# A change to a kernel

A Trainium2 kernel in raw Bass. Each change is traced through the code before it is run; then its result is given, and at the end why.

## The inputs

From the reference program:

~~~python
D_MODEL = 1024
BATCH = 1
SEQ = 256
DEPTH = 2
D_MIX = D_MODEL
HG_HEADS = 4
HG_WIDTH = D_MIX // 4
HG_HEAD_DIM = HG_WIDTH // HG_HEADS
HG_KEY_DIM = 64
HG_CHUNK = 16
LRU_WIDTH = D_MIX // 4
LRU_BLOCKS = 4
LRU_BLOCK_DIM = LRU_WIDTH // LRU_BLOCKS
CONV_WIDTH = 4
LRU_C = 8.0
DA_WIDTH = D_MIX - HG_WIDTH - LRU_WIDTH
DA_HEADS = 4
DA_HEAD_DIM = DA_WIDTH // (2 * DA_HEADS)
Q_BLOCK = 128
D_FF = 3584
N_EXPERTS = 8
TOP_K = 2
N_DENSE = (DEPTH + 1) // 2
N_MOE = DEPTH // 2
DN_ALPHA = (2.0 * DEPTH) ** 0.25
DN_BETA = (8.0 * DEPTH) ** -0.25
EPS = 1e-5
PROJ_SIZES = (HG_HEADS * HG_KEY_DIM, HG_HEADS * HG_KEY_DIM, HG_WIDTH, HG_WIDTH,
              LRU_WIDTH, LRU_WIDTH, DA_WIDTH, DA_WIDTH, DA_WIDTH)
PROJ_SPLITS = tuple(sum(PROJ_SIZES[:i + 1]) for i in range(len(PROJ_SIZES) - 1))
D_PROJ = sum(PROJ_SIZES)
kernel_name = 'hybrid_hgrn2_rglru_diffattn_moe_deepnorm'
~~~

The reference program's inputs, by name, type and shape:

~~~text
x: float32 [1, 256, 1024]
w_in: float32 [2, 1024, 3072]
w_out: float32 [2, 1024, 1024]
hg_lb_logits: float32 [2, 256]
hg_norm_g: float32 [2, 256]
lru_conv_w: float32 [2, 4, 256]
lru_conv_b: float32 [2, 256]
lru_wa: float32 [2, 4, 64, 64]
lru_ba: float32 [2, 256]
lru_wx: float32 [2, 4, 64, 64]
lru_bx: float32 [2, 256]
lru_lambda: float32 [2, 256]
da_lq1: float32 [2, 64]
da_lk1: float32 [2, 64]
da_lq2: float32 [2, 64]
da_lk2: float32 [2, 64]
da_norm_g: float32 [2, 512]
ln1_g: float32 [2, 1024]
ln1_b: float32 [2, 1024]
ln2_g: float32 [2, 1024]
ln2_b: float32 [2, 1024]
ffn_wg: float32 [1, 1024, 3584]
ffn_wu: float32 [1, 1024, 3584]
ffn_wd: float32 [1, 3584, 1024]
router_w: float32 [1, 1024, 8]
moe_wg: float32 [1, 8, 1024, 3584]
moe_wu: float32 [1, 8, 1024, 3584]
moe_wd: float32 [1, 8, 3584, 1024]
~~~

## The kernel

This version passes the check below. Parts that the changes do not touch are left out, as marked.

~~~python
import math
from contextlib import ExitStack
import concourse.bass as bass
from concourse import mybir
P = 128
SLOT_RAW = 3
SLOT_SPLIT = 3
AHEAD = 3
PIECE = 2048
FAR = -3.0e38
def decoder_trunk(nc, x, w_in, w_out, hg_lb_logits, hg_norm_g, lru_conv_w, lru_conv_b, lru_wa, lru_ba,
                  lru_wx, lru_bx, lru_lambda, da_lq1, da_lk1, da_lq2, da_lk2, da_norm_g,
# ... lines 13 to 16 left out
    _, SEQ, D = x.shape
    DEPTH = w_in.shape[0]
    TB = SEQ // P
    DC = D // P
    NCOL = w_in.shape[2] // 256
    F = ffn_wg.shape[2]
    FB = F // 512
    E = moe_wg.shape[1]
    TOP_K = 2
    HALF = P // 2
    HEAVY, OVER = 3, 5
    COLS = E + OVER
# ... lines 29 to 38 left out
    N_MIX = NCOL + len(OUT_ORDER)
    N_FFN = 6 * FB
    MIX0 = [l * (N_MIX + N_FFN) for l in range(DEPTH)]
    DENSE0 = MIX0[0] + N_MIX
    MOE0 = MIX0[1] + N_MIX
    NB = FB // 2 + 1
    ITEM0 = MOE0 + 12
    SEAM0 = ITEM0 + N_FFN - 14
    RING, ONCE = 14, 5
# ... lines 48 to 52 left out
    with ctx:
        def sb(name, shape, dt=f32, where=ctx):
            return where.enter_context(nc.sbuf_tensor(name, shape, dt))
        def sem(name):
            return ctx.enter_context(nc.semaphore(name))
        with ExitStack() as places:
            ring_t = [sb(f"raw{k}", [P, PIECE], f32, places) for k in range(SLOT_RAW + AHEAD + SLOT_SPLIT + 2)]
# ... lines 60 to 63 left out
        with ExitStack() as places:
            once_t = [sb(f"once{k}", [P, PIECE], f32, places) for k in range(ONCE)]
# ... lines 66 to 70 left out
        xres = sb("xres", [P, TB, D])
        ident = sb("ident", [P, P])
        iota_row = sb("iota_row", [P, P])
        before = sb("before", [P, P], bf16)
# ... lines 75 to 81 left out
        iota_half = sb("iota_half", [P, P])
# ... lines 83 to 87 left out
        lam_sum = sb("lam_sum", [1, 2 * DEPTH])
        lam_one = sb("lam_one", [1, DEPTH])
        lam_neg = sb("lam_neg", [P, DEPTH])
        lb = sb("lb", [P, DEPTH, 2])
        lb_rest = sb("lb_rest", [P, DEPTH, 2])
        lb_tmp = sb("lb_tmp", [P, 8])
        decay = sb("decay", [P, 2 * DEPTH])
        decay_neg = sb("decay_neg", [P, 2 * DEPTH])
# ... lines 96 to 103 stand in the diff
        rstd = sb("rstd", [P, TB])
        with ExitStack() as mixer_only:
            def mb(name, shape, dt=f32):
# ... lines 107 to 146 left out
        hid2 = [hid[:, 0:512], hid1[:, :]]
        with ExitStack() as places:
            extra_t = [sb(f"extra{k}", [P, PIECE], f32, places) for k in range(3)]
# ... lines 150 to 156 stand in the diff
        best_f = sb("best_f", [P, TB, 8])
        hot = sb("hot", [P, TOP_K, TB, E])
        gates = sb("gates", [P, 4, TB])
        routed = sb("routed", [P, TB, E], bf16)
        combine = sb("combine", [P, TB, E])
        place = sb("place", [P, TB, E])
# ... lines 163 to 166 left out
        count_sb = sb("count_sb", [P, E])
# ... lines 168 to 175 left out
        slot_gate = sb("slot_gate", [P, TB, COLS])
        slot_at = sb("slot_at", [P, TB, COLS])
# ... lines 178 to 181 left out
        gate_tok = sb("gate_tok", [P, TB])
# ... lines 183 to 185 left out
        pick = hid1[:, 0:SEQ].rearrange("p (t n) -> p t n", t=TB)
# ... lines 187 to 192 left out
        bank = [ctx.enter_context(nc.psum_tensor(f"bank{k}", [P, 512], f32)) for k in range(8)]
        full = [sem(f"full{k}") for k in range(SLOT_RAW)]
        got = [sem(f"got{k}") for k in range(RING)]
        got_once = [sem(f"got_once{k}") for k in range(ONCE)]
        hi_ready, lo_ready, used = sem("hi_ready"), sem("lo_ready"), sem("used")
        x_in = [sem(f"x_in{t}") for t in range(TB)]
        vec_in, gate_in, lam_in, norm_in, rw_in, stored = [
            sem(n) for n in "vec_in gate_in lam_in norm_in rw_in stored".split()]
        consts, consts2, lam_taken, vecT_done, vec_done, lam_exp, lam_done, lamB_done, lx_blank = [
            sem(n) for n in "consts consts2 lam_taken vecT_done vec_done lam_exp lam_done lamB_done lx_blank".split()]
        early_done, x_ready, xT_done, xT_hi_ready, xT_lo_ready, norm_used = [
            sem(n) for n in "early_done x_ready xT_done xT_hi_ready xT_lo_ready norm_used".split()]
        taken, f_ready, logf_done, qk_ready, rel_done, exp_done, side_done, level_done, level_taken = [
            sem(n) for n in ("taken f_ready logf_done qk_ready rel_done exp_done side_done "
                             "level_done level_taken").split()]
        xc_ready, gates_done, act_lru, tanh_done, root_in, root_done, gelu_in, gelu_sig, lru_out, lru_hi = [
            sem(n) for n in ("xc_ready gates_done act_lru tanh_done root_in root_done gelu_in gelu_sig "
                             "lru_out lru_hi").split()]
        score_done, score_taken, max_done, prob_done, ratio_done, w_done, wT_done, wT_taken = [
            sem(n) for n in "score_done score_taken max_done prob_done ratio_done w_done wT_done wT_taken".split()]
        hpv_done, hsq_done, hms_done, hstd_done, hgate_done, hout_done, hT_done, hT_hi_ready, mix_lo = [
            sem(n) for n in "hpv_done hsq_done hms_done hstd_done hgate_done hout_done hT_done hT_hi_ready mix_lo".split()]
        dpv_done, dsq_done, dms_done, dstd_done, dout_done, dT_done, dT_hi_ready = [
# ... lines 216 to 223 stand in the diff
            sem(n) for n in ("m_pick m_pickT m_pick_out m_slot m_gath m_xg_tok m_xgT m_xg_hi m_xg_lo "
                             "m_back m_acc").split()]
        m_silu, m_h, m_T, m_T_hi, m_T_lo, m_y_full, m_y_half = [
            sem(n) for n in "m_silu m_h m_T m_T_hi m_T_lo m_y_full m_y_half".split()]
        dve_step, act_step, pool_step = sem("dve_step"), sem("act_step"), sem("pool_step")
        def ring(c, turns=0):
            return c % SLOT_RAW, c % SLOT_SPLIT, 16 * (c // SLOT_RAW + 1) + 16 * (TURN // SLOT_RAW) * turns, c + TURN * turns
        actT = [t[:, :].rearrange("p (c t) -> p c t", c=DC) for t in (actT_hi, actT_lo)]
        xg_hi, xg_lo = actT_lo[:, 0:DC * P], actT_lo[:, DC * P:2 * DC * P]
        hT_hi, hT_lo = mixT_lo[:, 0:8 * P], mixT_lo[:, 8 * P:16 * P]
        xg = [t.rearrange("p (c t) -> p c t", c=DC) for t in (xg_hi, xg_lo)]
        hT = [t.rearrange("p (c t) -> p c t", c=8) for t in (hT_hi, hT_lo)]
        places = [SLOT_RAW + k for k in range(AHEAD)] + [(MOE0 + k) % SLOT_RAW for k in range(SLOT_RAW)] + [
            SLOT_RAW + AHEAD + (MOE0 + k) % SLOT_SPLIT for k in range(SLOT_SPLIT)] + [
            SLOT_RAW + AHEAD + SLOT_SPLIT + 1, SLOT_RAW + AHEAD + SLOT_SPLIT]
        parts = part_t + w_lo + [actT_hi, mixT_hi]
        ring_w = [ring_t[k][:, :] for k in places]
# ... lines 241 to 248 stand in the diff
        def early(c, i):
            return isinstance(i, int) and i == 0 and c - MOE0 < RING
        def slot_of(c, i=None):
            return c - MOE0 if early(c, i) else (c - MOE0 - ONCE) % RING
        def landed_at(c, i):
            return 16 if early(c, i) else 16 * ((c - MOE0 - ONCE) // RING + 1) + 16 * (N_FFN // RING) * i
        SILU_AT = [SEAM0 + 4, ITEM0, ITEM0 + 12, ITEM0 + 22]
        HID_AT = [SEAM0 + 8, ITEM0 + 4, ITEM0 + 16, ITEM0 + 24]
        def at(p):
            return SEAM0 + p if p < 8 else SEAM0 + p + 2 if p < 12 else SEAM0 + p - 32 if p >= 40 else ITEM0 + p - 12
# ... lines 259 to 264 stand in the diff
            return (1, (2 * r, 2 * r + 1)) if r < 2 else (0, tuple(range(DA_HEADS)))
        in_v = w_in.rearrange("l (c p) (b n) -> l b p c n", p=P, n=256)
        out_v = w_out.rearrange("l (q c p) n -> l q p c n", p=P, c=2)
# ... lines 268 to 277 left out
        def _(sp):
            def load(c, src, turns=0, reuse=True):
                slot, _, _, n = ring(c, turns)
                if reuse:
                    sp.wait_ge(lo_ready, n - SLOT_RAW + 1)
                dst = raw[slot][:, :].rearrange("p (c n) -> p c n", c=src.shape[1])
                sp.dma_start(dst, src).then_inc(full[slot], 16)
            def load_vectors():
                rows = [(hg_lb_logits, C_LB, 4), (hg_norm_g, C_HGN, 4), (lru_conv_b, C_CB, 4), (lru_ba, C_BA, 4),
                        (lru_bx, C_BX, 4), (lru_lambda, C_LAM, 4), (da_norm_g, C_DAN, 8)]
                for v, at, n in rows:
                    sp.dma_start(vec_rows[at:at + n, :], v.rearrange("l (c p) -> (l c) p", p=P)).then_inc(vec_in, 16)
                sp.dma_start(vec_rows[C_CW:C_CW + 16, :],
                             lru_conv_w.rearrange("l j (c p) -> (l j c) p", p=P)).then_inc(vec_in, 16)
                for k, v in enumerate((da_lq1, da_lk1, da_lq2, da_lk2)):
                    sp.dma_start(lam_rows[:, k, :], v.rearrange("(a l) d -> a (l d)", a=1)).then_inc(lam_in, 16)
            def load_router():
                sp.dma_start(rw[:, :, :], router_w[0].rearrange("(c p) e -> p c e", p=P)).then_inc(rw_in, 16)
            def load_mixer(l):
                for j in range(NCOL):
                    load(MIX0[l] + j, in_v[l, ORDER[j]], reuse=MIX0[l] + j >= SLOT_RAW)
                    if l == 0 and j == 0:
                        for t in range(TB):
                            sp.dma_start(xres[:, t, :], x[0, t * P:(t + 1) * P, :]).then_inc(x_in[t], 16)
# ... lines 302 to 305 left out
                for j, q in enumerate(OUT_ORDER):
                    load(MIX0[l] + NCOL + j, out_v[l, q])
            def load_piece(c, i, src, flat=False, first=False):
                k = c - MOE0
                slot = slot_of(c, 0 if first else i)
                where, landed = ring_w[slot], got[slot]
                if not first or k >= 2 * RING + ONCE:
                    sp.wait_ge(used, c + N_FFN * i - RING + 1)
                elif k >= RING + ONCE:
# ... lines 315 to 324 stand in the diff
                    sp.wait_ge(mix_lo, 4 * DEPTH)
# ... lines 326 to 332 stand in the diff
                if b < NB - 1:
                    for q in pieces:
                        load_piece(c + q, i, moe_up_v[m][e, :, 2 * q:2 * q + 2, 1024 * b:1024 * b + 1024], first=first)
                else:
                    for q in range(2):
                        load_piece(c + q, i, moe_up_v[m][e, :, 4 * q:4 * q + 4, 1024 * b:1024 * b + 512], first=first)
            def load_down(c, e, b, i, first=False, pieces=range(4)):
                for d in pieces if b < NB - 1 else range(2):
# ... lines 341 to 350 stand in the diff
                load_up(ITEM0 + 8, 0, e, 2, i, first)
                load_up(ITEM0 + 12, 1, e, 2, i, first)
                load_down(ITEM0 + 16, e, 1, i, first)
                load_up(ITEM0 + 20, 0, e, 3, i, first)
                load_up(ITEM0 + 22, 1, e, 3, i, first)
                load_down(ITEM0 + 24, e, 2, i, first)
                if last:
                    load_down(SEAM0, e, 3, i)
            def load_seam(e, e_next, i):
                load_up(SEAM0, 0, e_next, 0, i)
                load_up(SEAM0 + 4, 1, e_next, 0, i)
                load_down(SEAM0 + 8, e, 3, i)
                load_up(SEAM0 + 10, 0, e_next, 1, i)
            load_mixer(0)
            with sp.Fori(0, FB) as fb:
                for h in range(2):
                    for m in range(2):
                        load(DENSE0 + 2 * h + m, up_v[m][2 * fb + h], fb)
                for h in range(2):
# ... lines 370 to 375 stand in the diff
            load_blocks(0, 0, False, True)
            sp.wait_ge(items_done, 1)
            n_first = sp.value_load(item_i[0:1, 0:1], min_val=1, max_val=1 + OVER)
            def expert(col):
                return sp.value_load(item_i[0:1, bass.ds(col + 1, 1)], min_val=0, max_val=E - 1)
            def next_item(col, next_col, i, last=False):
                e = expert(col)
# ... lines 383 to 393 left out
            for q in range(2 * TB):
                sp.wait_ge(x_ready, 2 * TB * (2 * DEPTH - 1) + q + 1)
                cols = slice(q % 2 * 512, (q % 2 + 1) * 512)
                sp.dma_start(out[0, q // 2 * P:(q // 2 + 1) * P, cols], xres[:, q // 2, cols]).then_inc(stored, 16)
            sp.wait_ge(stored, 16 * 2 * TB)
# ... lines 399 to 401 left out
            def step(ins):
                count[0] += 1
                ins.then_inc(pool_step, 1)
                pool.wait_ge(pool_step, count[0])
# ... lines 406 to 473 left out
        def _(pe):
            def product(o, a, b, first, last):
                pe.matmul(o, a[0], b[0], start=first, stop=False, skip_group_check=True)
                pe.matmul(o, a[1], b[0], start=False, stop=False, skip_group_check=True)
                return pe.matmul(o, a[0], b[1], start=False, stop=last, skip_group_check=True)
# ... lines 479 to 482 left out
            def keep_clock(k, times, width=512):
                for _ in range(times):
                    pe.matmul(bank[k][:, 0:width], zeros[:, :], keep[0][:, 0:width] if width > P else zeros[:, :],
                              start=True, stop=True)
            def add_zero(k, times):
                for _ in range(times):
                    pe.matmul(bank[k][:, :], zeros[:, :], keep[0][:, :], start=False, stop=False,
                              skip_group_check=True)
            def transpose_x(n):
                for q in range(2 * TB):
# ... lines 493 to 498 left out
                    else:
                        pe.wait_ge(x_ready, 2 * TB * (n - 1) + q + 1)
                    for c in range(4):
                        last = pe.transpose(bank[q][:, c * P:(c + 1) * P],
                                            xres[:, t, (4 * h + c) * P:(4 * h + c + 1) * P], ident[:, :])
                    last.then_inc(xT_done, 1)
# ... lines 505 to 510 stand in the diff
                    pe.wait_ge(taken, NCOL * l + j - 3)
                for g in range(2):
                    for c in range(DC):
                        if ORDER[j] in TOKEN_MAJOR:
                            a = [t[:, c, g * P:(g + 1) * P] for t in actT]
# ... lines 516 to 520 left out
                last.then_inc(used, 1)
# ... lines 522 to 558 left out
            def scores(l, r):
                if r == 0:
                    pe.wait_ge(taken, NCOL * l + 9)
# ... lines 562 to 581 left out
            def out_project(l, j, between=None):
# ... lines 583 to 588 left out
                last.then_inc(used, 1)
            def out_project_attention(l):
                for t in range(TB):
                    for j in (2, 3):
# ... lines 593 to 597 left out
                        if t == 1:
                            last.then_inc(used, 1)
# ... lines 600 to 618 left out
            for l in range(DEPTH):
# ... lines 620 to 622 left out
                for j in range(NCOL):
                    project(l, j)
                    if j == 0 and l == 0:
                        pe.wait_ge(vec_in, 16 * 8)
                        pe.transpose(bank[7][:, 0:N_VEC], vec_rows[:, :], ident[0:N_VEC, 0:N_VEC]).then_inc(vecT_done, 1)
# ... lines 628 to 642 left out
                pe.wait_ge(taken, NCOL * (l + 1))
# ... lines 644 to 672 left out
                for h in range(DA_HEADS):
                    for t in range(TB):
                        last = pe.transpose(bank[4 + h // 2][:, (h % 2) * SEQ + t * P:(h % 2) * SEQ + (t + 1) * P],
                                            dout[:, t, h * P:(h + 1) * P], ident[:, :])
                last.then_inc(dT_done, 1)
# ... lines 678 to 686 stand in the diff
                with pe.Fori(0, FB) as fb:
                    for k in range(4):
                        w = piece(DENSE0 + k, 256, fb)
                        for g in range(2):
                            for c in range(DC):
                                last = product(bank[k][:, g * SEQ:(g + 1) * SEQ],
                                               [t[:, c, g * P:(g + 1) * P] for t in w],
                                               [t[:, c, :] for t in actT], c == 0, c == DC - 1)
                        last.then_inc(used, 1)
                    for h in range(2):
                        w = piece(DENSE0 + 4 + h, D, fb)
                        pe.wait_ge(d_lo, 2 * fb + h + 1)
                        for t in range(TB):
                            for c in range(2):
                                for n in range(2):
                                    last = product(bank[4 + 2 * t + n][:, :],
                                                   [m[:, 2 * h + c, t * P:(t + 1) * P] for m in mixT],
                                                   [v[:, c, n * 512:(n + 1) * 512] for v in w], False, True)
# ... lines 705 to 720 stand in the diff
            pe.matmul(bank[4][:, E:2 * E], all_ones[:, :], routed[:, 0, :], start=False, stop=True)
# ... lines 722 to 728 stand in the diff
                return [t.rearrange("p (c n) -> p c n", n=width)
                        for t in (w_hi[k][:, :], ring_lo[slot_of(at(p))])]
            def whole_piece(c, width, i):
                k = once_of(c, i)
                if k is not None:
                    pe.wait_ge(got_once[k], 16)
                    return once_w[k].rearrange("p (c n) -> p c n", n=width)
                pe.wait_ge(got[slot_of(c, i)], landed_at(c, i))
                return ring_w[slot_of(c, i)].rearrange("p (c n) -> p c n", n=width)
            def up_full(f, p, m, wide=True):
                for q in range(4 if wide else 2):
# ... lines 740 to 745 left out
                    last.then_inc(used, 1)
            def up_half(c0, m, i, wide=True):
                width = 512 if wide else 256
                for q in range(4 if wide else 2):
                    w = whole_piece(c0 + q, 2 * width, i)
                    for k in range(2 if wide else 4):
                        c = 2 * q + k if wide else 4 * q + k
                        for r in range(2):
                            last = pe.matmul(bank[m][HALF * r:HALF * r + HALF, 0:width],
                                             xh[:, c % 4, HALF * (c // 4):HALF * (c // 4) + HALF],
                                             w[:, k, width * r:width * r + width], start=c == 0, stop=c == DC - 1,
                                             skip_group_check=True, tile_position=(0, HALF * r))
                    last.then_inc(used, 1)
# ... lines 759 to 768 left out
            def down_full(f, p, n, pieces=range(4), first=False):
                pe.wait_ge(m_T_lo, n)
                for d in pieces:
# ... lines 772 to 777 left out
                    last.then_inc(used, 1)
            def down_half(c, n, i, wide=True, first=False):
                pe.wait_ge(m_T_lo, n)
                for d in range(4 if wide else 2):
                    w = whole_piece(c + d, D, i)
                    r, j = (d // 2, d % 2) if wide else (d, 0)
                    for k in range(2):
                        for m in range(2):
                            last = pe.matmul(bank[4][HALF * m:HALF * m + HALF, :],
                                             hTh[:, 2 * j + k, HALF * r:HALF * r + HALF],
                                             w[:, k, m * 512:(m + 1) * 512],
                                             start=first and d + k == 0, stop=False, skip_group_check=True,
# ... lines 790 to 795 stand in the diff
                    last = pe.matmul(bank[3][:, SEQ:SEQ + 1], pick[:, t, :], gate_tok[:, t:t + 1],
                                     start=t == 0, stop=t == TB - 1)
                last.then_inc(m_pickT, 1)
            def gather_full(n):
                pe.wait_ge(m_pick, n)
                for h in range(2):
                    for t in range(TB):
                        last = pe.matmul(bank[6 + h][:, :], pick[:, t, :], xs[:, t, h * 512:(h + 1) * 512],
# ... lines 804 to 806 left out
            def gather_half(n):
                pe.wait_ge(m_pick, n)
                for t in range(TB):
                    for r in range(2):
                        last = pe.matmul(bank[6][HALF * r:HALF * r + HALF, :], pick[:, t, 0:HALF],
                                         xs[:, t, r * 512:(r + 1) * 512], start=t == 0, stop=t == TB - 1,
                                         skip_group_check=True, tile_position=(0, HALF * r))
# ... lines 814 to 955 left out
        def _(act):
            count = [0]
            def step(ins):
                count[0] += 1
                ins.then_inc(act_step, 1)
                act.wait_ge(act_step, count[0])
            def hi(c, turns=0):
                slot, k, landed, n = ring(c, turns)
                act.wait_ge(full[slot], landed)
                if c >= SLOT_SPLIT:
                    act.wait_ge(used, n - SLOT_SPLIT + 1)
                act.activation(w_hi[k][:, :], raw[slot][:, :], ACT.Copy).then_inc(hi_ready, 1)
            def xT_hi(n):
                for q in range(2 * TB):
                    act.wait_ge(xT_done, 2 * TB * n + q + 1)
                    act.activation(xT_part(0, q), bank[q][:, :].rearrange("p (c t) -> p c t", c=4),
                                   ACT.Copy).then_inc(xT_hi_ready, 1)
# ... lines 973 to 988 left out
            def take_weights(l, n):
                act.wait_ge(wT_done, 3 * l + n + 1)
                act.activation(pairT[:, :, (1, 2, 0)[n], :, :],
                               bank[(6, 7, 5)[n]][:, :].rearrange("p (g h t) -> p g h t", g=2, h=2),
                               ACT.Copy).then_inc(wT_taken, 1)
            for l in range(DEPTH):
# ... lines 995 to 999 left out
                for j in range(NCOL):
                    hi(MIX0[l] + j + 3)
                    act.wait_ge(used, MIX0[l] + j + 1)
# ... lines 1003 to 1070 left out
                    if j == 8:
                        act.wait_ge(lru_out, l + 1)
                        act.activation(mixT_hi[:, 2 * SEQ:4 * SEQ], lr[:, :], ACT.Copy).then_inc(lru_hi, 1)
# ... lines 1074 to 1082 stand in the diff
                last.then_inc(hsq_done, 1)
                act.wait_ge(hms_done, l + 1)
                act.activation(head_r[:, :], head_ms[:, :], ACT.Sqrt, bias=eps[:, :],
                               scale=1.0 / HG_DIM).then_inc(hstd_done, 1)
                hi(MIX0[l] + N_MIX - 1)
# ... lines 1088 to 1105 left out
                for h in range(DA_HEADS):
                    last = act.activation(mixT_hi[:, (4 + h) * SEQ:(5 + h) * SEQ],
                                          bank[4 + h // 2][:, (h % 2) * SEQ:(h % 2 + 1) * SEQ], ACT.Copy,
# ... lines 1109 to 1111 left out
                if l == 0:
                    hi(DENSE0)
                norm_std(2 * l, 0)
# ... lines 1115 to 1123 stand in the diff
                        act.activation(hid_sig[:, 0:512], bank[2 * h][:, :], ACT.Silu).then_inc(d_silu, 1)
                        act.wait_ge(d_h, 2 * fb + h + 1)
                        act.activation(mixT_hi[:, h * 512:(h + 1) * 512], hid2[h], ACT.Copy).then_inc(d_hi, 1)
# ... lines 1127 to 1135 left out
            act.wait_ge(x_ready, 2 * TB * (2 * DEPTH - 1))
            for t in range(TB):
                act.activation(xs[:, t, :], xres[:, t, :], ACT.Copy).then_inc(xs_done, 1)
            act.wait_ge(gap_done, 1)
            act.activation(gates[:, 0, :], gates[:, 3, :], ACT.Exp).then_inc(gap_exp, 1)
            def hi_part(f, p, i):
# ... lines 1142 to 1144 left out
                act.wait_ge(used, c + N_FFN * i - back + 1)
                act.activation(w_hi[(split_count(f, p) - 1) % SLOT_SPLIT][:, :], ring_w[slot_of(c)],
                               ACT.Copy).then_inc(hi_ready, 1)
            def silu_full(n, done, wide=True):
                act.wait_ge(used, done)
# ... lines 1150 to 1153 left out
            def silu_half(n, done, wide=True, first=False):
                act.wait_ge(used, done)
# ... lines 1156 to 1159 left out
            def turned_full(n, wide=True):
                act.wait_ge(m_T, n)
                for k in range(2 if wide else 1):
                    act.activation(hT_hi[:, k * 512:(k + 1) * 512], bank[6 + k][:, :], ACT.Copy).then_inc(m_T_hi, 1)
# ... lines 1164 to 1168 left out
            def rows_half(n):
                act.wait_ge(m_gath, n)
                act.activation(xg_tok[:, 0:512], bank[6][:, :], ACT.Copy).then_inc(m_xg_tok, 1)
            def pick_out(n):
                act.wait_ge(m_pickT, n)
                act.activation(picked_next[:, :], bank[3][:, 0:SEQ + 1], ACT.Copy).then_inc(m_pick_out, 1)
            def pick_taken(n):
                act.wait_ge(m_pick_out, n)
                act.activation(pickT[:, :], picked_next[:, 0:SEQ], ACT.Copy)
                act.activation(gate_slot[:, :], picked_next[:, SEQ:SEQ + 1], ACT.Copy).then_inc(m_slot, 1)
            def gathered_full(n):
                act.wait_ge(m_xgT, n)
                for k in range(2):
                    act.activation(xg_hi[:, k * 512:(k + 1) * 512], bank[6 + k][:, :],
                                   ACT.Copy).then_inc(m_xg_hi, 1)
            def output_full(n, done):
                act.wait_ge(used, done)
# ... lines 1186 to 1189 left out
            def output_half(n, done):
                act.wait_ge(used, done)
                act.wait_ge(m_slot, n)
                act.activation(y_tok[:, 0:512], bank[4][:, :], ACT.Copy, scale=gate_slot[:, :]).then_inc(m_y_half, 1)
# ... lines 1194 to 1286 left out
        def _(dve):
            count = [0]
            def step(ins):
                count[0] += 1
                ins.then_inc(dve_step, 1)
                dve.wait_ge(dve_step, count[0])
            def lo(c, turns=0):
                slot, k, _, n = ring(c, turns)
                dve.wait_ge(hi_ready, n + 1)
                dve.tensor_tensor(w_lo[k][:, :], raw[slot][:, :], w_hi[k][:, :].bitcast(f32),
                                  ALU.subtract).then_inc(lo_ready, 1)
            def mark(ins):
                count[0] += 1
                ins.then_inc(dve_step, 1)
                return count[0]
            def xT_lo_part(n, q):
                dve.wait_ge(xT_hi_ready, 2 * TB * n + q + 1)
                dve.tensor_tensor(xT_part(1, q), bank[q][:, :].rearrange("p (c t) -> p c t", c=4),
                                  xT_part(0, q).bitcast(f32), ALU.subtract).then_inc(xT_lo_ready, 1)
            def xT_lo(n):
                for q in range(2 * TB):
                    xT_lo_part(n, q)
            def half(t, h):
                return xres[:, t, h * 512:(h + 1) * 512]
            def norm_statistics(n, t, first=None):
# ... lines 1312 to 1314 left out
                for h in range(2):
                    if first is not None:
                        dve.wait_ge(dve_step, made[h])
                    last = mark(dve.bn_stats(stats[:, t, h, :], half(t, h)))
                dve.wait_ge(dve_step, last)
                dve.bn_aggr(mean_var[:, t, :], stats[:, t, :, :].rearrange("p a b -> p (a b)")).then_inc(var_done, 1)
            def norm_apply(n, t):
# ... lines 1322 to 1328 left out
                dve.wait_ge(dve_step, r)
                for h in range(2):
                    dve.scalar_tensor_tensor(half(t, h), half(t, h), rstd[:, t:t + 1],
                                             norm_gb[:, 1, h * 512:(h + 1) * 512], ALU.mult,
                                             ALU.add).then_inc(x_ready, 1)
            def residual_norm(n, first, early, early_count, count_used):
                dve.wait_ge(early, early_count)
                norm_statistics(n, 0, first)
                norm_apply(n, 0)
                dve.wait_ge(used, count_used)
                norm_statistics(n, 1, first)
# ... lines 1340 to 1346 stand in the diff
                v, o = [t[:, :].rearrange("p (b two h) -> p b two h", two=2, h=h) for t in (r, rel[m % 2])]
                edge = v[:, :, 0, h - 1:h].to_broadcast((P, 2 * SEQ // (2 * h), h))
                dve.tensor_tensor(o[:, :, 0, :], edge, v[:, :, 0, :], ALU.subtract)
                dve.tensor_tensor(o[:, :, 1, :], v[:, :, 1, :], edge, ALU.subtract).then_inc(rel_done, 1)
# ... lines 1351 to 1452 left out
            for l in range(DEPTH):
# ... lines 1454 to 1464 left out
                dve.wait_ge(taken, NCOL * l + 2)
# ... lines 1466 to 1469 left out
                dve.wait_ge(dve_step, last)
# ... lines 1471 to 1483 left out
                dve.wait_ge(taken, NCOL * l + 3)
                for j in range(4):
                    made = []
                    for c in range(2):
# ... lines 1488 to 1492 left out
                        else:
                            dve.wait_ge(dve_step, conv_step[c])
# ... lines 1495 to 1497 left out
                dve.wait_ge(dve_step, last)
                dve.sem_inc(xc_ready, 1)
                for m in range(1, HG_LEVELS):
                    if m == 1 and l == 0:
                        dve.wait_ge(lamB_done, 1)
                        dve.tensor_scalar(lam_neg[:, :], bank[7][:, 0:DEPTH], -1.0, None, ALU.mult).then_inc(lam_taken, 1)
# ... lines 1504 to 1508 left out
                    if m == 1:
                        dve.wait_ge(taken, NCOL * l + 4)
# ... lines 1511 to 1513 left out
                    if m == 3:
# ... lines 1515 to 1518 left out
                        dve.scalar_tensor_tensor(lt, lgelu, 1.0, lt, ALU.add, ALU.mult).then_inc(root_in, 1)
# ... lines 1520 to 1527 left out
                    if m == 6:
                        dve.wait_ge(lru_hi, l + 1)
                        s = slice(2 * SEQ, 4 * SEQ)
                        dve.tensor_tensor(mixT_lo[:, s], lr[:, :], mixT_hi[:, s].bitcast(f32),
                                          ALU.subtract).then_inc(mix_lo, 1)
# ... lines 1533 to 1571 left out
                for h in range(DA_HEADS):
                    if h % 2 == 0:
                        dve.wait_ge(dT_hi_ready, 2 * l + h // 2 + 1)
                    s = slice((4 + h) * SEQ, (5 + h) * SEQ)
                    last = dve.scalar_tensor_tensor(mixT_lo[:, s], bank[4 + h // 2][:, (h % 2) * SEQ:(h % 2 + 1) * SEQ],
                                                    da_g[:, 4 * l + h:4 * l + h + 1], mixT_hi[:, s].bitcast(f32),
                                                    ALU.mult, ALU.subtract)
                    if h % 2:
# ... lines 1580 to 1592 stand in the diff
                        dve.wait_ge(d_silu, 2 * fb + h + 1)
                        dve.tensor_tensor(hid2[h], hid_sig[:, 0:512], bank[2 * h + 1][:, :], ALU.mult).then_inc(d_h, 1)
                        dve.wait_ge(d_hi, 2 * fb + h + 1)
                        s = slice(h * 512, (h + 1) * 512)
                        dve.tensor_tensor(mixT_lo[:, s], hid2[h], mixT_hi[:, s].bitcast(f32),
                                          ALU.subtract).then_inc(d_lo, 1)
                    for k in range(2, 5):
                        lo(DENSE0 + k, fb)
                    hidden(0)
                    lo(DENSE0 + 5, fb)
                    hidden(1)
# ... lines 1604 to 1618 stand in the diff
            for k in range(TOP_K):
                last = mark(dve.tensor_tensor(hot[:, k, :, :], iota_row[:, 0:E].unsqueeze(1).to_broadcast((P, TB, E)),
# ... lines 1621 to 1626 stand in the diff
            step(dve.tensor_tensor(gates[:, 2, :], gates[:, 0, :], gates[:, 1, :], ALU.mult))
            for t in range(TB):
                last = mark(dve.tensor_scalar(combine[:, t, :], hot[:, 0, t, :], gates[:, 1, t:t + 1], None, ALU.mult))
            dve.wait_ge(dve_step, last)
# ... lines 1631 to 1642 stand in the diff
                                       size_key[:, :].unsqueeze(2).to_broadcast((P, E, E)), ALU.is_gt))
                step(dve.reduce_sum(order[:, :], above[:, :, :], axis=AX))
                mark(dve.tensor_copy(cap[:, 0:1], order[:, 0:1]))
                step(dve.tensor_scalar(cap[:, 1:E], order[:, 1:E], HEAVY + 0.5, float(HALF), ALU.is_lt, ALU.mult))
                mark(dve.tensor_scalar(low[:, :], order[:, :], HEAVY + 0.5, None, ALU.is_lt))
                step(dve.tensor_scalar(cap[:, :], cap[:, :], float(HALF), None, ALU.add))
                step(dve.tensor_tensor(excess[:, :], count_sb[:, :], cap[:, :], ALU.subtract))
# ... lines 1650 to 1653 left out
            def order_overflow():
# ... lines 1655 to 1678 left out
                dve.wait_ge(dve_step, a)
# ... lines 1680 to 1685 left out
            def order_slots():
# ... lines 1687 to 1690 left out
                dve.wait_ge(dve_step, b)
# ... lines 1692 to 1695 left out
            def lo_part(f, p):
                slot = slot_of(at(p))
                dve.wait_ge(hi_ready, split_count(f, p))
                dve.tensor_tensor(ring_lo[slot], ring_w[slot], w_hi[(split_count(f, p) - 1) % SLOT_SPLIT][:, :].bitcast(f32),
                                  ALU.subtract).then_inc(lo_ready, 1)
            def hidden_full(n, done, wide=True):
                dve.wait_ge(m_silu, n)
                dve.wait_ge(used, done)
# ... lines 1704 to 1707 left out
            def hidden_half(n, done, wide=True):
                dve.wait_ge(m_silu, n)
                dve.wait_ge(used, done)
                width = 512 if wide else 256
                dve.tensor_tensor(hid[:, 0:width], hid_sig[:, 0:width], bank[1][:, 0:width], ALU.mult).then_inc(m_h, 1)
            def turned_full(f, b, wide=True):
                for k in range(2 if wide else 1):
                    s = slice(k * 512, (k + 1) * 512)
                    dve.wait_ge(m_T_hi, 7 * f + 2 * b + k + 1)
                    last = dve.tensor_tensor(hT_lo[:, s], bank[6 + k][:, :], hT_hi[:, s].bitcast(f32), ALU.subtract)
                last.then_inc(m_T_lo, 1)
            def turned_half(n, wide=True, to=2):
                dve.wait_ge(m_T, n)
# ... lines 1721 to 1729 stand in the diff
                    dve.wait_ge(m_xg_hi, 2 * f + k + 1)
                    last = dve.tensor_tensor(xg_lo[:, s], bank[6 + k][:, :], xg_hi[:, s].bitcast(f32), ALU.subtract)
# ... lines 1732 to 1735 left out
            def accumulate(i, full):
                for q in range(2 * TB):
# ... lines 1738 to 1740 left out
                    dve.tensor_tensor(half(t, h), half(t, h), bank[4 + 2 * t + h][:, :], ALU.add).then_inc(m_acc, 1)
# ... lines 1742 to 1793 left out
            def seam_half_half(i):
                gathered_half(i + 2)
# ... lines 1796 to 1802 stand in the diff
            order_experts()
            hidden_half(1, MOE0 + 8)
# ... lines 1805 to 1853 left out
~~~

## The check

Each version is built for the chip and then run in the instruction-level simulator with its race detector on. The run must end, and the outputs must be finite and agree with the reference within bounds. A version can fail by a data race, a semaphore race, a deadlock, NaN or inf, wrong values, a read of memory that it has not written, or a refusal by the build. The simulator fills memory that was never written with NaN and refuses most reads of bytes that still belong to an earlier tile.

## Change 1, to the kernel above

~~~diff
--- before.py
+++ after.py
@@ -96,8 +96,6 @@
         soft = sb("soft", [P, 4, 2 * DEPTH])
         da_g = sb("da_g", [P, DEPTH * 4])
         rw = sb("rw", [P, DC, E])
-        rw_hi = sb("rw_hi", [P, DC, E], f32r)
-        rw_lo = sb("rw_lo", [P, DC, E], f32r)
         stats = sb("stats", [P, TB, 2, 6])
         mean_var = sb("mean_var", [P, TB, 2])
         std = sb("std", [P, TB])
@@ -150,7 +148,6 @@
         extra_part = [sb(f"extra_part{k}", [P, PIECE], f32r) for k in range(3)]
         xg_tok = sb("xg_tok", [P, D])
         picked_next = sb("picked_next", [P, SEQ + 1])
-        logitT = sb("logitT", [E, SEQ])
         logit = sb("logit", [P, TB, E])
         best = sb("best", [P, TB, 8])
         best_at = sb("best_at", [P, TB, 8], u32)
@@ -216,8 +213,8 @@
             sem(n) for n in "dpv_done dsq_done dms_done dstd_done dout_done dT_done dT_hi_ready".split()]
         soft_ready, decay_done, var_done, ln_std = [sem(n) for n in "soft_ready decay_done var_done ln_std".split()]
         d_silu, d_h, d_hi, d_lo, dense_early = [sem(n) for n in "d_silu d_h d_hi d_lo dense_early".split()]
-        rw_hi_done, rw_split, logitT_done, logitT_taken, logit_done, gap_done, gap_exp = [
-            sem(n) for n in "rw_hi_done rw_split logitT_done logitT_taken logit_done gap_done gap_exp".split()]
+        x_whole, x_whole_end, logit_done, gap_done, gap_exp, m_gate = [
+            sem(n) for n in "x_whole x_whole_end logit_done gap_done gap_exp m_gate".split()]
         routed_done, rank_done, items_done, xs_done, xs_free = [
             sem(n) for n in "routed_done rank_done items_done xs_done xs_free".split()]
         m_pick, m_pickT, m_pick_out, m_slot, m_gath, m_xg_tok, m_xgT, m_xg_hi, m_xg_lo, m_back, m_acc = [
@@ -241,8 +238,8 @@
         ring_lo = [parts[k][:, :] for k in places]
         ring_w[SLOT_RAW + AHEAD:SLOT_RAW + AHEAD] = [t[:, :] for t in extra_t]
         ring_lo[SLOT_RAW + AHEAD:SLOT_RAW + AHEAD] = [t[:, :] for t in extra_part]
-        once_w = [once_t[(MOE0 + k) % SLOT_SPLIT][:, :] for k in range(SLOT_SPLIT)] + [
-            once_t[SLOT_SPLIT][:, :], once_t[SLOT_SPLIT + 1][:, :]]
+        once_w = [once_t[SLOT_SPLIT + 1][:, :]] + [once_t[(MOE0 + k) % SLOT_SPLIT][:, :] for k in range(SLOT_SPLIT)] + [
+            once_t[SLOT_SPLIT][:, :]]
         def once_of(c, i):
             k = c - MOE0 - RING
             return k if isinstance(i, int) and i == 0 and 0 <= k < ONCE else None
@@ -259,6 +256,9 @@
         def lin(p):
             return at(p) - N_FFN if p < 12 else at(p)
         mixT = [t[:, :].rearrange("p (c t) -> p c t", c=DC) for t in (mixT_hi, mixT_lo)]
+        x_whole_t = ring_t[SLOT_RAW + AHEAD + SLOT_SPLIT][:, :].rearrange("p (c t) -> p c t", c=DC)
+        def x_whole_part(q):
+            return x_whole_t[:, 4 * (q % 2):4 * (q % 2) + 4, q // 2 * P:(q // 2 + 1) * P]
         def xT_part(k, q):
             return actT[k][:, 4 * (q % 2):4 * (q % 2) + 4, q // 2 * P:(q // 2 + 1) * P]
         def round_heads(r):
@@ -315,10 +315,10 @@
                     sp.wait_ge(used, c - RING - ONCE + 1)
                 elif k >= RING:
                     where, landed = once_w[once_of(c, i)], got_once[once_of(c, i)]
-                    if k == RING + ONCE - 1:
-                        sp.wait_ge(logitT_done, 1)
+                    if k == RING:
+                        sp.wait_ge(used, MIX0[1] + NCOL)
                     else:
-                        sp.wait_ge(used, MOE0 + min(k - RING - 2, 0))
+                        sp.wait_ge(used, MOE0 + min(k - RING - 3, 0))
                 elif AHEAD <= k < AHEAD + SLOT_RAW:
                     sp.wait_ge(lo_ready, c - AHEAD - SLOT_RAW + 1)
                 elif AHEAD + SLOT_RAW <= k < AHEAD + SLOT_RAW + 3:
@@ -326,7 +326,7 @@
                 elif AHEAD + SLOT_RAW + 3 <= k < RING - 1:
                     sp.wait_ge(used, MOE0 + min(k - RING + 3, 0))
                 elif k == RING - 1:
-                    sp.wait_ge(logitT_done, 1)
+                    sp.wait_ge(logit_done, TB)
                 dst = where if flat else where.rearrange("p (c n) -> p c n", c=src.shape[1])
                 sp.dma_start(dst, src).then_inc(landed, 16)
             def load_up(c, m, e, b, i, first=False, pieces=range(4)):
@@ -341,10 +341,10 @@
                     load_piece(c + d, i, moe_down_v[2 * FB * e + 4 * b + d], True, first)
             def load_blocks(e, i, last, first=False):
                 if first:
-                    load_up(ITEM0, 1, e, 1, i, first, (0, 2, 3))
-                    load_down(ITEM0 + 4, e, 0, i, first, (0, 1))
+                    load_up(ITEM0, 1, e, 1, i, first, (0, 3))
+                    load_down(ITEM0 + 4, e, 0, i, first, (0, 1, 2))
                     load_up(ITEM0, 1, e, 1, i, first, (1,))
-                    load_down(ITEM0 + 4, e, 0, i, first, (2, 3))
+                    load_down(ITEM0 + 4, e, 0, i, first, (3,))
                 else:
                     load_up(ITEM0, 1, e, 1, i)
                     load_down(ITEM0 + 4, e, 0, i)
@@ -370,6 +370,7 @@
                     load(DENSE0 + 4 + h, down_v[2 * fb + h], fb)
             load_router()
             load_mixer(1)
+            load_up(ITEM0, 1, 0, 1, 0, True, (2,))
             load_up(MOE0, 0, 0, 0, 0, True, (3,))
             load_up(MOE0 + 4, 1, 0, 0, 0, True)
             load_up(MOE0 + 8, 0, 0, 1, 0, True)
@@ -505,6 +506,31 @@
                 if n:
                     keep_clock(7, 6)
                 pe.wait_ge(xT_lo_ready, 2 * TB * (n + 1))
+            def route_x():
+                def turn(q):
+                    pe.wait_ge(x_ready, 2 * TB * (2 * DEPTH - 2) + q + 1)
+                    for c in range(4):
+                        last = pe.transpose(bank[q][:, c * P:(c + 1) * P],
+                                            xres[:, q // 2, (4 * (q % 2) + c) * P:(4 * (q % 2) + c + 1) * P], ident[:, :])
+                    last.then_inc(xT_done, 1)
+                def logits(t, chunks):
+                    for c in chunks:
+                        last = pe.matmul(bank[5][:, t * E:(t + 1) * E], x_whole_t[:, c, t * P:(t + 1) * P], rw[:, c, :],
+                                         start=c == 0, stop=c == DC - 1, skip_group_check=True)
+                    return last
+                turn(0)
+                turn(1)
+                keep_clock(7, 6)
+                pe.wait_ge(rw_in, 16)
+                pe.wait_ge(x_whole, 2)
+                logits(0, range(DC)).then_inc(logit_done, 1)
+                turn(2)
+                turn(3)
+                keep_clock(7, 2)
+                pe.wait_ge(x_whole, 3)
+                logits(1, range(4))
+                pe.wait_ge(x_whole_end, 1)
+                logits(1, range(4, DC)).then_inc(logit_done, 1)
             def project(l, j):
                 w = piece(MIX0[l] + j, 256)
                 if j >= 4:
@@ -678,9 +704,10 @@
                 add_zero(0, 8)
                 out_project_attention(l)
                 keep_clock(7, 8)
+                if l:
+                    route_x()
+                    continue
                 transpose_x(2 * l + 1)
-                if l:
-                    continue
                 for k in range(4):
                     pe.matmul(bank[4 + k][:, :], zeros[:, :], keep[0][:, :], start=True, stop=False,
                               skip_group_check=True)
@@ -705,16 +732,7 @@
                             if t == 0:
                                 last.then_inc(dense_early, 1)
                         last.then_inc(used, 1)
-            pe.wait_ge(rw_split, 1)
-            for c in range(DC):
-                last = product(bank[4][0:E, 0:SEQ], [rw_hi[:, c, :], rw_lo[:, c, :]], [a[:, c, :] for a in actT],
-                               c == 0, c == DC - 1)
-            last.then_inc(logitT_done, 1)
-            keep_clock(6, 6)
-            pe.wait_ge(logitT_taken, 1)
-            for t in range(TB):
-                last = pe.transpose(bank[5][:, t * E:(t + 1) * E], logitT[:, t * P:(t + 1) * P], ident[0:E, 0:E])
-            last.then_inc(logit_done, 1)
+            keep_clock(6, 5)
             pe.wait_ge(routed_done, 1)
             pe.matmul(bank[4][:, 0:E], before[:, :], routed[:, 0, :], start=True, stop=True)
             pe.matmul(bank[4][:, E:2 * E], before[:, :], routed[:, 1, :], start=True, stop=False)
@@ -722,7 +740,7 @@
             pe.matmul(bank[4][:, 2 * E:3 * E], all_ones[:, :], routed[:, 0, :], start=True, stop=False)
             pe.matmul(bank[4][:, 2 * E:3 * E], all_ones[:, :], routed[:, 1, :], start=False,
                       stop=True).then_inc(rank_done, 1)
-            keep_clock(3, 8)
+            keep_clock(3, 4)
             def split_piece(f, p, width):
                 pe.wait_ge(lo_ready, split_count(f, p))
                 k = (split_count(f, p) - 1) % SLOT_SPLIT
@@ -790,6 +808,7 @@
                                              tile_position=(0, HALF * m))
                     last.then_inc(used, 1)
             def take_pick(n):
+                pe.wait_ge(m_gate, n)
                 for t in range(TB):
                     pe.transpose(bank[3][:, t * P:(t + 1) * P], pick[:, t, :], ident[:, :])
                 for t in range(TB):
@@ -1074,9 +1093,6 @@
                     if j >= 10:
                         softmax(l, j - 10)
                 softmax(l, 2)
-                if l == DEPTH - 1:
-                    act.wait_ge(rw_in, 16)
-                    act.activation(rw_hi[:, :, :], rw[:, :, :], ACT.Copy).then_inc(rw_hi_done, 1)
                 act.wait_ge(hpv_done, l + 1)
                 for t in range(TB):
                     last = act.activation(hsq[:, t * 256:(t + 1) * 256], bank[4 + t][:, 0:256], ACT.Square)
@@ -1115,9 +1131,13 @@
                 if l == 0:
                     hi(DENSE0 + 1)
                 norm_std(2 * l, 1)
+                if l:
+                    for q in range(3):
+                        act.wait_ge(xT_done, 2 * TB * (2 * l + 1) + q + 1)
+                        act.activation(x_whole_part(q), bank[q][:, :].rearrange("p (c t) -> p c t", c=4),
+                                       ACT.Copy).then_inc(x_whole, 1)
+                    continue
                 xT_hi(2 * l + 1)
-                if l:
-                    continue
                 with act.Fori(0, FB) as fb:
                     def hidden(h):
                         act.wait_ge(used, DENSE0 + 2 * h + 2 + TURN * fb)
@@ -1340,7 +1360,6 @@
                 norm_apply(n, 1)
                 dve.wait_ge(x_ready, 2 * TB * (n + 1))
                 dve.sem_inc(norm_used, 1)
-                xT_lo(n + 1)
             def relative(l, m):
                 h = 1 << (m - 1)
                 r = run[0 if h <= 8 else 1 if h <= 32 else 2]
@@ -1580,13 +1599,10 @@
                         last.then_inc(mix_lo, 1)
                 if l == 0:
                     lo(DENSE0)
-                if l == DEPTH - 1:
-                    dve.wait_ge(rw_hi_done, 1)
-                    dve.tensor_tensor(rw_lo[:, :, :], rw[:, :, :], rw_hi[:, :, :].bitcast(f32),
-                                      ALU.subtract).then_inc(rw_split, 1)
                 residual_norm(2 * l, 0, early_done, l + 1, m0 + N_MIX)
                 if l:
                     continue
+                xT_lo(2 * l + 1)
                 lo(DENSE0 + 1)
                 with dve.Fori(0, FB) as fb:
                     def hidden(h):
@@ -1604,15 +1620,13 @@
                     lo(DENSE0 + 6, fb)
                     lo(DENSE0 + 7, fb)
                 residual_norm(1, 4, dense_early, 2 * FB, DENSE0 + N_FFN)
-            dve.wait_ge(logitT_done, 1)
-            dve.tensor_copy(logitT[:, :], bank[4][0:E, 0:SEQ]).then_inc(logitT_taken, 1)
-            dve.wait_ge(logit_done, 1)
-            step(dve.tensor_copy(logit[:, :, :], bank[5][:, 0:TB * E].rearrange("p (t e) -> p t e", t=TB)))
+                xT_lo(2)
+            dve.wait_ge(xT_done, 4 * TB * DEPTH)
+            dve.tensor_copy(x_whole_part(3), bank[3][:, :].rearrange("p (c t) -> p c t", c=4)).then_inc(x_whole_end, 1)
             for t in range(TB):
-                last = mark(dve.max(best[:, t, :], logit[:, t, :]))
-            dve.wait_ge(dve_step, last)
-            dve.tensor_tensor(gates[:, 3, :], best[:, :, 1], best[:, :, 0], ALU.subtract).then_inc(gap_done, 1)
-            for t in range(TB):
+                dve.wait_ge(logit_done, t + 1)
+                step(dve.tensor_copy(logit[:, t, :], bank[5][:, t * E:(t + 1) * E]))
+                step(dve.max(best[:, t, :], logit[:, t, :]))
                 last = mark(dve.max_index(best_at[:, t, :], best[:, t, :], logit[:, t, :]))
             dve.wait_ge(dve_step, last)
             step(dve.tensor_copy(best_f[:, :, :], best_at[:, :, :]))
@@ -1621,6 +1635,19 @@
                                               best_f[:, :, k:k + 1].to_broadcast((P, TB, E)), ALU.is_equal))
             dve.wait_ge(dve_step, last)
             dve.tensor_tensor(routed[:, :, :], hot[:, 0, :, :], hot[:, 1, :, :], ALU.add).then_inc(routed_done, 1)
+            dve.tensor_tensor(gates[:, 3, :], best[:, :, 1], best[:, :, 0], ALU.subtract).then_inc(gap_done, 1)
+            def choose_rows(col, slots):
+                for t in range(TB):
+                    last = dve.tensor_scalar(pick[:, t, :], slots, slot_at[:, t, col], None, ALU.is_equal)
+                last.then_inc(m_pick, 1)
+            def choose_gates(col):
+                dve.tensor_copy(gate_tok[:, :], slot_gate[:, :, col].rearrange("p t a -> p (t a)")).then_inc(m_gate, 1)
+            dve.wait_ge(rank_done, 1)
+            rank = bank[4][:, 0:TB * E].rearrange("p (t e) -> p t e", t=TB)
+            step(dve.scalar_tensor_tensor(place[:, :, :], rank, 1.0, routed[:, :, :], ALU.add, ALU.mult))
+            step(dve.tensor_scalar(slot_at[:, :, 0:1], place[:, :, 0:1], -1.0, None, ALU.add))
+            choose_rows(slice(0, 1), iota_half[:, :])
+            mark(dve.tensor_copy(count_sb[:, :], bank[4][:, 2 * E:3 * E]))
             dve.wait_ge(gap_exp, 1)
             step(dve.tensor_scalar(gates[:, 1, :], gates[:, 0, :], 1.0, None, ALU.add))
             step(dve.reciprocal(gates[:, 1, :], gates[:, 1, :]))
@@ -1631,12 +1658,9 @@
             for t in range(TB):
                 last = mark(dve.scalar_tensor_tensor(combine[:, t, :], hot[:, 1, t, :], gates[:, 2, t:t + 1],
                                                      combine[:, t, :], ALU.mult, ALU.add))
-            dve.wait_ge(rank_done, 1)
-            rank = bank[4][:, 0:TB * E].rearrange("p (t e) -> p t e", t=TB)
-            step(dve.scalar_tensor_tensor(place[:, :, :], rank, 1.0, routed[:, :, :], ALU.add, ALU.mult))
-            step(dve.tensor_scalar(slot_at[:, :, 0:1], place[:, :, 0:1], -1.0, None, ALU.add))
+            dve.wait_ge(dve_step, last)
             step(dve.tensor_copy(slot_gate[:, :, 0:1], combine[:, :, 0:1]))
-            mark(dve.tensor_copy(count_sb[:, :], bank[4][:, 2 * E:3 * E]))
+            choose_gates(slice(0, 1))
             def order_experts():
                 step(dve.scalar_tensor_tensor(size_key[:, :], count_sb[:, :], float(E), tie[:, :], ALU.mult, ALU.add))
                 step(dve.tensor_tensor(above[:, :, :], size_key[:, :].unsqueeze(1).to_broadcast((P, E, E)),
@@ -1721,9 +1745,8 @@
                 k = 4 if wide else 2
                 dve.tensor_copy(hTh[:, 0:k, :].rearrange("p k r -> p (k r)"), bank[to][:, 0:k * P]).then_inc(m_T_lo, 1)
             def choose(col, slots):
-                for t in range(TB):
-                    dve.tensor_scalar(pick[:, t, :], slots, slot_at[:, t, col], None, ALU.is_equal)
-                dve.tensor_copy(gate_tok[:, :], slot_gate[:, :, col].rearrange("p t a -> p (t a)")).then_inc(m_pick, 1)
+                choose_rows(col, slots)
+                choose_gates(col)
             def gathered_full(f):
                 for k in range(2):
                     s = slice(k * 512, (k + 1) * 512)
@@ -1796,7 +1819,6 @@
                 turned_half(NB * i + 4, False)
                 hidden_half(NB * i + 5, HID_AT[0] + N_FFN * i)
                 accumulate(i, False)
-            choose(slice(0, 1), iota_half[:, :])
             dve.wait_ge(xs_done, TB)
             dve.tensor_scalar(xres[:, :, :], xres[:, :, :], ALPHA, None, ALU.mult).then_inc(m_acc, 4)
             gathered_half(1)
~~~

### Trace

1. Hunks in diff order.
   - `rw_hi`, `rw_lo` and `logitT` are removed.
   - The five router semaphores give way to `x_whole`, `x_whole_end` and `m_gate`; `logit_done` stays.
   - `once_w` is rotated so that `once_t[4]` comes first.
   - `x_whole_t` is a view of `ring_t[9]`, `[P, 8, 256]` in f32.
   - The load waits for k=13 to 16 and k=18 and the piece order on the sync queue change.
   - `route_x` on the tensor queue uses banks 0..3, 5 and 7. The old logit product is removed and the `keep_clock` counts change.
   - `take_pick` waits on `m_gate`.
   - The scalar queue copies three quarters of x.
   - `xT_lo` leaves `residual_norm` and is called explicitly.
   - The vector queue copies the last quarter, reads logits per t, and chooses rows before gates.

2. Constants: TB=2, DC=8, NCOL=12, N_MIX=16, FB=7, N_FFN=42. This gives MIX0=[0,58], DENSE0=16, MOE0=74, ITEM0=86, SEAM0=114.

3. Which ring slot is `x_whole_t`? `places` is 3,4,5, 2,0,1, 8,6,7, 10,9. Three extras are inserted at index 6, so `ring_w[13]` is `ring_t[9]`, meaning k=13 (c=87). Its load now waits `logit_done` >= TB=2. The second increment sits on the last `logits(1, ...)` matmul. Matmuls complete in program order, so all reads of `x_whole_t` are over.

4. Does the x view overwrite something live? `parts[9]` is `actT_hi`, the apparent counterpart of `ring_t[9]`, though the lines that place it are left out. The new writes wait `xT_done` >= 13, 14, 15 (scalar) and 16 (vector), and PE raises these after every layer 1 projection. Earlier transposes account for 3·4=12, so the thresholds match.

5. Quarters: q=0,1 are chunks 0..3 and 4..7 of t=0, and q=2,3 are the same chunks of t=1. `logits(0, range(DC))` waits `x_whole` >= 2. `logits(1, range(4))` waits 3, and chunks 4..7 wait `x_whole_end` >= 1. Every byte has a writer before its reader. Both matmul operands are f32 in SBUF with 8 output columns, and `rw_in` >= 16 is now awaited on PE, replacing the removed scalar wait.

6. Do the turns overwrite unread banks? `turn(q)` waits `x_ready` >= 8+q+1. The norm for t=0 raises it to 10 and t=1 to 12, the thresholds the old `transpose_x(3)` used. No cycle appears: of the turns, `logits(0)` needs only 0 and 1, and turns 2 and 3 need the vector norm of t=1.

7. Once slots: k=14 goes to `once_t[4]` after `used` >= 70, k=15,16,17 to `once_t[2]`, `[0]`, `[1]` after 72, 73, 74, and k=18 to `once_t[3]` after 74.
   - Pieces 71, 72 and 73 are the last on split slots 2, 0 and 1, so the three waits fit.
   - For k=14 the old wait was `logitT_done`. If the tile is `actT_lo`, as that wait suggests, its last readers are the projections of pieces 58..69, covered by `used` >= 70. Its later writer `xT_lo(3)` is gone. The placing lines are left out.
   - PE uses the same `once_of`, so names and semaphores agree.

8. Can the sync queue stall? c=88 is issued after `load_mixer(1)`, whose loads are all issued by then, so `used` reaches 70 without later loads. The first `load_blocks` gives c=86,89,90,91,92,87,93. c=87 needs the logits. c=93 needs `used` >= 75, which is piece 74, in ring slot 0 and already loaded. Pieces 86..93 each appear once, counting c=88 earlier.

9. `xT_lo`: layer 0 calls `xT_lo(1)` and, after the dense block, `xT_lo(2)`; only `xT_lo(3)` disappears. No printed line waits for `xT_lo_ready` >= 16, since `transpose_x(3)` is not called.

10. Vector chain after the logits: each copy and `max` is a `step`, so `max_index` and the gap subtraction see finished data. `mark(count_sb)` is covered by the following `step`, because the wait includes it. `combine` now has `dve.wait_ge(dve_step, last)` before `slot_gate` reads it. `pick` reads `slot_at` after a step.

11. Split choose: each call increments `m_pick` and `m_gate` once. Of the two results, the gather matmuls of `gather_half(n)` need only `pick`. `take_pick(n)` also reads `gate_tok` and has the new wait `m_gate` >= n. The `count_sb` read of bank 4 now falls after the `m_pick` increment. The next printed PE write to bank 4, in `down_half`, waits `m_T_lo`, which the vector queue raises later.

12. Is bank 5 shared at one moment? PE writes `bank[5][:, t * E:(t + 1) * E]`, columns 0..7 for t=0 and 8..15 for t=1: one 2 KiB bank, all four quadrants. The vector queue issues:
    - the copy of `bank[3]`, `.then_inc(x_whole_end, 1)`;
    - `dve.wait_ge(logit_done, 1)`;
    - `dve.tensor_copy(logit[:, 0, :], bank[5][:, 0:8])`.

    PE issues `logits(0)` with `logit_done` to 1, turns 2 and 3, `logits(1, range(4))`, then `pe.wait_ge(x_whole_end, 1)` and `logits(1, range(4, DC))`.

13. Ordering at that point: `logit_done` >= 1 is met long before, so the vector read may start right behind the copy of `bank[3]`. That copy's increment, `x_whole_end`, frees PE's chunks 4..7 into bank 5. Nothing orders that read against these four matmuls: PE waits on no signal from after the read, and the read waits only for 1, not 2. The read stands right behind the copy of `bank[3]` and PE's chunks 4..7 wait for that copy, so overlap is the likely schedule.

14. Are disjoint columns enough? The Trainium skill's PSUM page says two engines on one bank × quadrant at once collide even at disjoint columns, the run ends with error and readers mostly get wrong data; ordering must be by bank. The old code waited for one `logit_done` after both transposes, so bank 5 was quiet when read. Reading values after t=1's `start` is harmless in itself, since only bits are cleared.

15. Do the other new accesses share a bank? The scalar read of bank 2 meets PE's write of bank 3, and the vector read of bank 3 meets `logits(1)` in bank 5. `keep_clock(6, 5)` and `keep_clock(3, 4)` touch banks with no pending printed reader. All of these are separate banks.

16. Weighing: semaphore counts, the slot rotation and the values hold on the printed lines. One fault remains, the unordered read of bank 5 for t=0 beside PE's t=1 writes. It exists on every schedule as a missing order, and the bytes are disjoint, so it counts only if the race check works by bank. The check's data race class names bank conflicts. The forecast is a PSUM bank conflict on bank 5, with a pass as the alternative if the detector compares bytes only.

Verdict before the run: it fails with a data race (chance of passing: 42 in 100).

### Result

The version failed with a data race.

~~~text
PsumBankConflict: PSUM bank conflict (core 0): PE WRITE(bank5) and the earlier DVE READ(bank5) both use PSUM bank 5, partitions 0-31, and nothing orders them: the earlier instruction is DVE instruction #439 and engine PE is only synchronized with DVE instructions through #437.
Prior Instruction I-10820 : DVE TensorCopy wait:S[logit_done]>=1 out=[dt.float32@logit_set:[[16, 128], [1, 8]]] in=[dt.float32@bank5_set:[[512, 128], [1, 8]]]  update:S[dve_step]++1
Current Instruction I-5097 :  PE Matmult wait:S[x_whole]>=3 out=[dt.float32@bank5_set+8:[[512, 128], [1, 8]]] in=[dt.float32@rw_set:[[64, 128], [1, 8]], dt.float32@raw9_set+128:[[2048, 128], [1, 128]]] start_tensor_calc=True stop_tensor_calc=False tile_size=(128, 128) tile_position=(0, 0) 
~~~

## Trying a fix

Steps 12 to 14 found this: DVE #439 reads bank 5 after `logit_done` >= 1, while PE's `x_whole` >= 3 matmul, chunk 0 of t=1, knows DVE only through #437. Giving each t its own bank, 4 or 5, supplies the separation and keeps the early read.

~~~diff
--- before.py
+++ after.py
@@ -516,5 +516,5 @@
                 def logits(t, chunks):
                     for c in chunks:
-                        last = pe.matmul(bank[5][:, t * E:(t + 1) * E], x_whole_t[:, c, t * P:(t + 1) * P], rw[:, c, :],
+                        last = pe.matmul(bank[4 + t][:, 0:E], x_whole_t[:, c, t * P:(t + 1) * P], rw[:, c, :],
                                          start=c == 0, stop=c == DC - 1, skip_group_check=True)
                     return last
@@ -1626,5 +1626,5 @@
             for t in range(TB):
                 dve.wait_ge(logit_done, t + 1)
-                step(dve.tensor_copy(logit[:, t, :], bank[5][:, t * E:(t + 1) * E]))
+                step(dve.tensor_copy(logit[:, t, :], bank[4 + t][:, 0:E]))
                 step(dve.max(best[:, t, :], logit[:, t, :]))
                 last = mark(dve.max_index(best_at[:, t, :], best[:, t, :], logit[:, t, :]))
~~~

The t=0 read is now in bank 4 and the t=1 matmuls are in bank 5. PE's next bank 4 write waits `routed_done`, raised after both copies; `keep_clock(6, 5)` touches neither bank. The last earlier readers of bank 4 are the layer 1 attention copies, which precede `x_ready` and `x_whole`. The remaining risk is a fault hidden so far, in the left-out tile placement or in the earlier `m_pick`. A pass is likelier than not. Chance of passing: 82 in 100.

The patched version passed the check.

The run confirms that one bank per token block removes the conflict with every wait unchanged; the patched version was not run on a chip. It cures the fault: reader and matmuls now use different banks, and the t=0 read may still overlap the t=1 product. It adds no order and gives up no part of the change. No other printed place needs the same mend. That every earlier access to bank 4 is ordered before the t=0 product rests in part on left-out lines; the pass shows no fault there.

## Why change 1 failed

The rule is in the message and on the Trainium skill's PSUM page: accesses of two engines to one bank × quadrant need an order, even at disjoint columns. Before the change, one `logit_done` after both transposes released a single read of bank 5. If the accesses overlapped on a chip, the page gives `PSUM_COLLISION` and mostly wrong data for the reader.

The trace in hindsight. The forecast was right, and steps 12 to 14 decided it. Step 13 tied the race to "these four matmuls", chunks 4..7, released by `x_whole_end`. They are unordered too, but the reported matmul is the first of chunks 0..3, which waits only for `x_whole` >= 3; the step left that pair out, so "Steps 12 to 14 found this" in the try credits them with too much.

Step 1 is false in "five router semaphores give way": four go, `rw_hi_done`, `rw_split`, `logitT_done` and `logitT_taken`. Step 7 is false in "For k=14 the old wait was `logitT_done`": that wait stood at k=18 (`k == RING + ONCE - 1`), which then held `once_t[4]`, while k=14 waited for `used` >= 72. Step 16 is false in "The check's data race class names bank conflicts": the check lists a data race and does not mention banks.

The doubt in step 16, whether the check works by bank, is settled: columns 0..7 and 8..15 were flagged. The `actT_lo` placement in step 7 and the `actT_hi` remark in step 4 rested on left-out lines; the pass of the patched version shows no fault there.

To carry over. When one wait for a whole PSUM result is split into a wait per part, check that the parts still being written lie in another bank or other quadrants than the part being read, or that a wait orders the read against those writes. Later filler matmuls need the same check.
